# A change to a kernel

A Trainium2 kernel in raw Bass. Each change is traced through the code before it is run; then its result is given, and at the end why.

## The inputs

From the reference program:

~~~python
D_MODEL = 1024
BATCH = 1
SEQ = 256
DEPTH = 2
EPS = 1e-6
HEAD_DIM = 64
Q_BLOCK = 128
LRU_WIDTH = 512
LRU_BLOCKS = 8
LRU_BLOCK = LRU_WIDTH // LRU_BLOCKS
CONV_WIDTH = 4
LRU_C = 8.0
NSA_HEADS = 8
NSA_KV_GROUPS = 2
NSA_HPG = NSA_HEADS // NSA_KV_GROUPS
CMP_LEN = 32
CMP_STRIDE = 16
CMP_HIDDEN = 128
SLC_LEN = 64
SLC_TOPN = 8
WIN = 512
FORCE_SCORE = 1e4
DSA_HEADS = 16
DSA_KV_HEADS = 2
DSA_HPG = DSA_HEADS // DSA_KV_HEADS
IDX_HEADS = 8
IDX_DIM = 64
IDX_TOPK_MAX = 256
D_FF = -(-8 * D_MODEL // (3 * 256)) * 256
NSA_Q = NSA_HEADS * HEAD_DIM
NSA_KV = NSA_KV_GROUPS * HEAD_DIM
IN0_SIZES = (LRU_WIDTH, LRU_WIDTH, NSA_Q, NSA_KV, NSA_KV, NSA_KV, NSA_KV, NSA_KV, NSA_KV, NSA_HEADS * 3)
IN0 = sum(IN0_SIZES)
MIX0 = LRU_WIDTH + NSA_Q
IN1_SIZES = (DSA_HEADS * HEAD_DIM, DSA_KV_HEADS * HEAD_DIM, DSA_KV_HEADS * HEAD_DIM, IDX_HEADS * IDX_DIM, IDX_DIM, IDX_HEADS)
IN1 = sum(IN1_SIZES)
MIX1 = DSA_HEADS * HEAD_DIM
CTX_LEN = 256
GRID_W = 64
SGU_HEADS = 4
def setup_inputs(seed=0):
    out = dict(first_inputs(seed))
    for name, value in second_inputs(seed + 1).items():
        if name != "x":
            out[name + "_2"] = value
    return out
def setup_inputs(seed=0):
    import zlib
    import numpy as np
    out = dict(_drawn_inputs(seed))
    spreads = {}
    factors = {'l0_norm_mix': 3.662,
     'l0_norm_ffn': 3.116,
     'l0_mod_b': 3.351,
     'l0_conv_b': 5.316,
     'l0_lru_ba': 8.0,
     'l0_lru_bx': 8.0,
     'l0_cmp_pe_k': 6.521,
     'l0_cmp_w1_k': 2.673,
     'l1_norm_mix': 3.104,
     'l1_norm_ffn': 3.239,
     'l1_mod_b': 3.961,
     'ctx_2': 3.563,
     'b_ada_2': 4.067,
     'sgu_norm_2': 8.0,
     'b_sgu_2': 8.0,
     'q_lora_norm_2': 8.0,
     'kv_lora_norm_2': 8.0,
     'q_norm_2': 8.0,
     'k_norm_2': 8.0}
    for name, (base, spread) in spreads.items():
        noise = np.random.default_rng([zlib.crc32(name.encode()), seed]).standard_normal(out[name].shape)
        drawn = base * np.exp(spread * noise) if base else spread * noise
        out[name] = __import__('jax').numpy.asarray(drawn.astype(out[name].dtype))
    for name, factor in factors.items():
        out[name] = (out[name] * factor).astype(out[name].dtype)
    return out
~~~

## The kernel

This version passes the check below. Parts that the changes do not touch are left out, as marked.

~~~python
from contextlib import ExitStack
import numpy as np
import concourse.bass as bass
from concourse import mybir
F32 = mybir.dt.float32
ACT = mybir.ActivationFunctionType
ALU = mybir.AluOpType
X = mybir.AxisListType.X
P = 128
D = 1024
DC = D // P
T = 256
NT = T // P
F = 2816
FC = F // P
EPS = 1e-6
HD = 64
# ... lines 18 to 22 left out
CMP_LEN, CMP_STRIDE = 32, 16
# ... lines 24 to 27 left out
GE = P // CAP
# ... lines 29 to 55 left out
def ada(matrix, first=0, end=12):
    return [("ada", matrix, s) for s in range(first, end)]
ADA_AT = {
# ... lines 59 to 96 left out
    for layer in range(2):
# ... lines 98 to 106 left out
def program(nc, A):
    ctx = ExitStack()
    with ctx:
        def sb(name, cols):
            return ctx.enter_context(nc.sbuf_tensor(name, [P, cols], F32))
        def sem(name):
            return ctx.enter_context(nc.semaphore(name))
# ... lines 114 to 116 left out
        hT_ = sb("hT", DC * T)
        tab = sb("tab", C_ROPE - C_CAUSAL)
        ones = sb("ones", P)
# ... lines 120 to 124 left out
        small = sb("small", 232)
# ... lines 126 to 128 left out
        banks = [ctx.enter_context(nc.psum_tensor(f"bank{i}", [P, 512], F32)) for i in range(8)]
# ... lines 130 to 132 left out
        xT, cT, hT = v3(xT_, 0, DC, T), v3(cT_, 0, DC, T), v3(hT_, 0, DC, T)
# ... lines 134 to 148 left out
        MODO = [0, 48, 96, 192]
        def mod(matrix, seg, c, n=1, cond=0):
            if matrix < 2:
                o = MODO[matrix] + seg * 8 + c
                return mods[:, o:o + n]
            o = MODO[matrix] + (seg * 8 + c) * 2 + cond
            return mods[:, o:o + 2 * n - 1:2] if n > 1 else mods[:, o:o + 1]
# ... lines 156 to 159 left out
        for k, key in enumerate(pieces):
# ... lines 161 to 166 left out
        slot_of, before, landed, count = [], [], [], [0] * MOE_SLOTS
        freed = [-1] * SLOTS + [None] * (MOE_SLOTS - SLOTS)
        for k, key in enumerate(pieces):
# ... lines 170 to 183 left out
        slot_loaded = [sem(f"slot_loaded{i}") for i in range(MOE_SLOTS)]
        slots_released = sem("slots_released")
        loads, early_loads = sem("loads"), sem("early_loads")
        tab_loaded, x_loaded, ctx_loaded = sem("tab_loaded"), sem("x_loaded"), sem("ctx_loaded")
        row_loads = sem("row_loads")
        out_copied, stored = sem("out_copied"), sem("stored")
        pe_to_dve, dve_read = sem("pe_to_dve"), sem("dve_read")
        pe_to_act, act_read = sem("pe_to_act"), sem("act_read")
        pe_phase, act_phase, dve_phase = sem("pe_phase"), sem("act_phase"), sem("dve_phase")
        dve_chain, act_chain = sem("dve_chain"), sem("act_chain")
        dve_made_for_pe, act_made_for_pe = sem("dve_made_for_pe"), sem("act_made_for_pe")
# ... lines 195 to 202 stand in the diff
        ada_product_done = sem("ada_product_done")
        gu_ready, silu_ready, act_ready = sem("gate_up_ready"), sem("silu_ready"), sem("act_ready")
        acc_ready = sem("acc_ready")
        scores_ready, negmax_ready, exp_done = sem("scores_ready"), sem("negmax_ready"), sem("exp_done")
        probs_ready, turned, turned_copied = sem("probs_ready"), sem("turned"), sem("turned_copied")
        index_added = sem("index_added")
        gathered, xs_ready = sem("gathered"), sem("xs_ready")
        gu_done, hid_silu, hid_ready = sem("gu_done"), sem("hid_silu"), sem("hid_ready")
        hid_turned, hid_copied, y_ready, y_read = sem("hid_turned"), sem("hid_copied"), sem("y_ready"), sem("y_read")
        weights_ready, weights_turned = sem("weights_ready"), sem("weights_turned")
        spread_done, spread_added = sem("spread_done"), sem("spread_added")
# ... lines 214 to 272 left out
        yT = v3(scr, 0, DC, T)
# ... lines 274 to 276 left out
        actT = af.take(4, T)
# ... lines 278 to 320 left out
        xs = [ax.take(DC, P) for _ in range(2)]
# ... lines 322 to 334 left out
        def source(key):
# ... lines 336 to 358 left out
            if kind == "out":
                layer, half = key[1:]
# ... lines 361 to 403 left out
        def _(sp):
            sp.dma_start(tab[:, :], A["shape_tables"][:, C_CAUSAL:C_ROPE]).then_inc(tab_loaded, 16)
            sp.dma_start(tok_in[:, :, :], A["x"][0].rearrange("(t p) d -> p t d", p=P)).then_inc(x_loaded, 16)
            def load_small():
                o = 0
                for n in VEC_NAMES[2]:
                    sp.dma_start(vec_rows[o:o + VEC_ROWS[n], 2, :], vector_rows(n)).then_inc(loads, 16)
# ... lines 411 to 416 left out
                for i, n in enumerate(("l0_cmp_pe_k", "l0_cmp_pe_v")):
                    for j in range(2):
                        sp.dma_start(pe_rows[:, i * P + j * HD:i * P + j * HD + HD], A[n]).then_inc(loads, 16)
# ... lines 420 to 437 left out
            def load_ada(layer, first, end):
                pieces_ = ada_beside_ffn(layer)
                before = len(ada_ops[0]) if layer else 0
                for i in range(first, min(end, len(pieces_))):
                    if i == 0:
                        sp.wait_ge(slots_released, index[("out", layer, 0)][0] + 1)
                    if i >= ADA_SLOTS:
                        sp.wait_ge(ada_product_done,
# ... lines 446 to 449 left out
                    sp.dma_start(ada_slots[at % ADA_SLOTS], src).then_inc(ada_slot_loaded[at % ADA_SLOTS], 16)
            k = 0
            while k < len(pieces):
                key = pieces[k]
                if before[k] >= 0:
                    sp.wait_ge(slots_released, before[k] + 1)
                for (p0, p1), (o, n), src in source(key):
                    dst = slot(k)[p0:p1, o:o + n]
                    if len(src.shape) == 3:
                        dst = dst.rearrange("p (a b) -> p a b", a=src.shape[1])
                    sp.dma_start(dst, src).then_inc(slot_loaded[slot_of[k]], 16)
                if k in ada_at:
                    load_ada(*ada_at[k])
                k += 1
# ... lines 464 to 470 stand in the diff
                if key == ("mla", 0) \
                        and ("mla", 0) not in pieces[:k - 1]:
                    sp.wait_ge(ada_cols, ada_total)
                    for l in range(2):
                        sp.dma_start(v3(wrt, l * P, DC, NE),
# ... lines 476 to 478 left out
                if key == ("mla", 1) and pieces[k - 3][0] == "moe":
                    sp.wait_ge(slots_released, k - 2)
                    load_rows(1)
            sp.wait_ge(out_copied, DC // 2)
            sp.dma_start(A["out"][0].rearrange("(t p) d -> p t d", p=P), tok_in[:, :, :]).then_inc(stored, 16)
            sp.wait_ge(stored, 16)
# ... lines 485 to 490 stand in the diff
            return [(qt, cp, g) for qt in range(NT) for cp in range(4) for g in range(2)]
        def mla_units():
            return [(qt, h) for qt in range(NT) for h in range(MH)]
# ... lines 494 to 500 stand in the diff
            def mm(out, lhsT, rhs, start=True, stop=True, signal=None):
                ins = nc.tensor.matmul(out, lhsT, rhs, start=start, stop=stop, skip_group_check=True)
                if signal is not None:
                    ins.then_inc(signal, 1)
                elif owed:
                    owed.pop(0)
                    ins.then_inc(slots_released, 1)
                return ins
# ... lines 509 to 519 left out
            def from_dve():
                n["from_dve"] += 1
                pe.wait_ge(dve_made_for_pe, n["from_dve"])
            def from_act():
                n["from_act"] += 1
                pe.wait_ge(act_made_for_pe, n["from_act"])
            def bank_for_dve():
                k = n["dve"]
                n["dve"] += 1
                if k >= 2:
                    pe.wait_ge(dve_read, k - 1)
                return banks[k % 2]
            def bank_for_act():
                k = n["act"]
                n["act"] += 1
                if k >= 2:
                    pe.wait_ge(act_read, k - 1)
                if n["turned"] > n["columns_read"]:
                    pe.wait_ge(ada_read, n["turned"])
                    n["columns_read"] = n["turned"]
                return banks[2 + k % 2]
            def use(key):
                k = n["piece"]
                assert pieces[k] == key, (pieces[k], key)
                n["piece"] += 1
                pe.wait_ge(slot_loaded[slot_of[k]], landed[k])
                return slot(k)
            def release():
                owed.append(1)
            def settle():
# ... lines 550 to 577 stand in the diff
                k = n["ada"] - 1
                matrix, s = ada_log[-1]
                lo, m = (0, 1) if matrix < 2 else (1, 2)
                pe.wait_ge(ada_copied, k + 1)
# ... lines 582 to 586 left out
            def ada_pieces(keys, turn_last=True):
                for key in keys:
                    w = use(key).rearrange("p (c n) -> p c n", c=DC)
                    k = n["ada"]
                    if k >= 1:
                        pe.wait_ge(ada_copied, k)
                    if n["act"] > n["jobs_read"]:
                        pe.wait_ge(act_read, n["act"])
                        n["jobs_read"] = n["act"]
                    for c in range(DC):
                        j = c % 4
                        mm(banks[2][32 * j:32 * j + 32, :], csil[:, c, :], w[:, c, :], start=(c < 4),
                           stop=(c >= 4), signal=ada_rows if c == DC - 1 else None)
                    release()
                    if n["ada"] > n["turned"]:
                        ada_columns()
                        n["turned"] += 1
                    n["ada"] += 1
                    ada_log.append(key[1:])
                if turn_last and n["ada"] > n["turned"]:
                    ada_columns()
                    n["turned"] += 1
            def ada_sum(products):
# ... lines 610 to 613 left out
                if n["act"] > n["jobs_read"]:
                    pe.wait_ge(act_read, n["act"])
# ... lines 616 to 620 left out
            def ada_turn():
                k = n["ada"] - 1
                pe.wait_ge(ada_copied, k + 1)
                pe.wait_ge(ada_read, k)
                for j in range(4):
# ... lines 626 to 655 stand in the diff
                for s in range(steps):
                    nf = min(4, FC - 4 * s)
                    wg = use(("wg", layer, s))[:, 0:DC * nf * P].rearrange("p (c n) -> p c n", c=DC)
                    wu = use(("wu", layer, s))[:, 0:DC * nf * P].rearrange("p (c n) -> p c n", c=DC)
                    for k in range(nf):
                        f = 4 * s + k
                        b = banks[(f_base + f) % 2]
                        if f >= 2:
                            pe.wait_ge(act_ready, f_base + f - 1)
# ... lines 665 to 672 stand in the diff
                            mm(b[:, T:2 * T], wu[:, c, k * P:(k + 1) * P], hT[:, c, :],
                               start=(c == 0), stop=(c == DC - 1),
                               signal=gu_ready if c == DC - 1 else None)
                        if k > 0:
                            if k == 1:
                                wd = use(("wd", layer, s))[:, 0:nf * D].rearrange("p (c n) -> p c n", c=nf)
                            down(f - 1, wd, k - 1, False)
                        if f - 1 in done:
                            ada_sum(before + 32 * (done[f - 1] + 1))
                        if f - 2 in done:
                            ada_turn()
                    release()
                    release()
                    down(4 * s + nf - 1, wd, nf - 1, True)
                n["gu"] += FC
                settle()
# ... lines 689 to 720 left out
            b = bank_for_dve()
            for t in range(2):
                rows = sum(VEC_ROWS[m] for m in VEC_NAMES[t])
                turn(b[:, t * P:t * P + rows], vec_rows[0:rows, t, :], pe_to_dve if t else None)
            pe.wait_ge(x_loaded, 16)
            turn_stream(tok_in, bank_for_dve, pe_to_dve)
            from_dve()
            from_act()
            ada_pieces(ADA_AT["start"][:1], False)
            norm(hT)
            ada_pieces(ADA_AT["start"][1:])
            pe.wait_ge(loads, N_LOADS)
            b = bank_for_dve()
            turn(b[:, 0:third_rows], vec_rows[0:third_rows, 2, :])
            for i in range(2):
# ... lines 736 to 743 stand in the diff
            release()
            w = use(("in0", 0)).rearrange("p (c n) -> p c n", c=DC)
            for m in range(LC):
                b = bank_for_act()
                to_T(b[:, 0:T], w, m * P, P, signal=pe_to_act)
            release()
            w = use(("in0", 2)).rearrange("p (c n) -> p c n", c=DC)
# ... lines 751 to 835 left out
            def V(i, ptu):
# ... lines 837 to 844 left out
                for s, vt in enumerate((vs0, vw0)):
                    for k in range(nb):
                        last = s == 1 and k == nb - 1
                        mm(o, vt[:, k, lo:lo + HD], ptu[:, (s * nb + k) * P:(s * nb + k + 1) * P],
                           start=False, stop=last, signal=pe_to_dve if last and g else None)
# ... lines 850 to 863 stand in the diff
                to_T_halves(b[:, 0:T], wq, (m * HD, m * HD), pe_to_act if m % 2 else pe_to_dve)
            release()
            release()
            w = use(("in1", 2)).rearrange("p (c n) -> p c n", c=DC)
            w3 = use(("in1", 3))[:, 0:DC * 328].rearrange("p (c n) -> p c n", c=DC)
            b = bank_for_act()
            to_T(b[:, 0:T], w, 0, P, signal=pe_to_act)
# ... lines 871 to 910 left out
            def V1(i, ptu):
# ... lines 912 to 916 left out
                for s in range(2):
                    for k in range(nb):
                        last = k == nb - 1
                        mm(b[lo:lo + HD, s * P:(s + 1) * P], v1[:, k, lo:lo + HD],
                           ptu[:, (s * nb + k) * P:(s * nb + k + 1) * P], start=(k == 0), stop=last,
# ... lines 922 to 937 stand in the diff
                        to_T(banks[4][:, c * T:(c + 1) * T], w, 256 + c * P, P)
                w2 = use(("in2", layer, 2))[:, 0:DC * 192].rearrange("p (c n) -> p c n", c=DC)
                to_T_halves(banks[5][:, T:2 * T], (w2, w2), (P, P))
                to_T(banks[5][:, 0:T], w2, 0, P, signal=pe_made_for_act)
                if full_:
                    b = bank_for_dve()
# ... lines 944 to 1068 left out
                from_dve()
                release()
                release()
                attention(len(units2), S2, V2, lambda i: nk // P, pt2, pr2)
                mixed()
                out_proj([("out2", layer, 0), ("out2", layer, 1)], yT)
# ... lines 1075 to 1082 stand in the diff
                for t in range(NT):
                    to_tok(b[:, t * NE:(t + 1) * NE], wr, 0, NE, t, h=mhT, signal=pe_to_dve if t else None)
                def turn_tokens(t):
                    for half in range(2):
                        b = bank_for_act()
# ... lines 1088 to 1103 left out
            def experts(layer, streams):
# ... lines 1105 to 1148 left out
                for g in range(NG):
                    pe.wait_ge(xs_ready, n["xs"])
                    for kind in range(2):
                        for s4 in range(4):
                            w = use(("moe", layer, kind, g, s4)).rearrange("p (e s n) -> p e s n", e=GE, s=2)
                            for c2 in range(2):
                                c = 2 * s4 + c2
                                for i, s in enumerate(streams):
                                    for j in range(GE):
                                        last = c2 == 1 and i == ns - 1 and j == GE - 1
# ... lines 1159 to 1176 left out
                    for f in range(4):
                        w = use(("moe", layer, 2, g, f)).rearrange("p (e n) -> p e n", e=GE)
                        for i, s in enumerate(streams):
                            if f == 0:
                                pe.wait_ge(hid_copied, halves_ + g * ns + i + 1)
                            for half in range(2):
                                for j in range(GE):
                                    last = half == 1 and i == ns - 1 and j == GE - 1
# ... lines 1185 to 1203 left out
        def _(act):
# ... lines 1205 to 1211 left out
            def link(ins):
                n["chain"] += 1
                ins.then_inc(act_chain, 1)
                act.wait_ge(act_chain, n["chain"])
            def job():
                k = n["act"]
                n["act"] += 1
                act.wait_ge(pe_to_act, k + 1)
                return banks[2 + k % 2]
            def from_dve():
                n["from_dve"] += 1
                act.wait_ge(dve_made_for_act, n["from_dve"])
# ... lines 1224 to 1239 stand in the diff
                    act.wait_ge(xn_ready, n["xn"])
                    nc.scalar.activation(dst[:, c, :], xn_[:, c, :], ACT.Identity, bias=B(c),
                                         scale=scale(c) if scale else 1.0).then_inc(h_ready, 1)
            def norm(src, dst, xn_, B, std_, sq, chunks=True, scale=None):
                norm_sums(src, std_, sq, chunks)
                if B:
                    norm_shift(dst, xn_, B, scale)
            def ada_pieces(count):
                for _ in range(count):
                    k = n["ada"]
                    n["ada"] += 1
                    act.wait_ge(ada_rows, k + 1)
                    if k >= 2:
                        act.wait_ge(ada_cols, k - 1)
                    nc.scalar.copy(brow[:, (k % 2) * 512:(k % 2 + 1) * 512], banks[2][:, :])\
                        .then_inc(ada_copied, 1)
            def ffn(layer):
                done = ada_group_done(layer)
                preload(ACT.Silu)
                for f in range(FC):
                    k = n["gu"]
                    n["gu"] += 1
                    act.wait_ge(gu_ready, k + 1)
                    if f >= 2:
                        act.wait_ge(act_ready, k - 1)
                    nc.scalar.activation(sil[:, k % 2, :], banks[k % 2][:, 0:T], ACT.Silu)\
                        .then_inc(silu_ready, 1)
                    if f - 1 in done:
                        ada_pieces(1)
            def attention(N, segs, pr_, pt_, scale, nb_of, sums, negs, fill=0):
# ... lines 1270 to 1272 left out
                for i in range(N + 2):
                    if i >= 2:
                        u = u0 + i - 2
                        nb = nb_of(i - 2)
                        act.wait_ge(turned, u + 1)
                        nc.scalar.copy(pt_[:, u % 2, 0:nb * P], banks[6 + u % 2][:, 0:nb * P])\
                            .then_inc(turned_copied, 1)
                    if i < N:
# ... lines 1281 to 1284 left out
                        for s in range(segs):
                            ins = nc.scalar.activation(
                                pr_[:, u % 2, s * nk:(s + 1) * nk], banks[4 + u % 2][:, s * nk:(s + 1) * nk],
                                ACT.Exp, bias=negs[:, (u % 2) * 2 + s:(u % 2) * 2 + s + 1],
                                scale=scale_of(i),
# ... lines 1290 to 1387 left out
            def mixers(layer, stream):
                full_ = stream == 1 or layer == 0
                src = xT if stream else cT
                cond = 0 if stream else 1
# ... lines 1392 to 1403 left out
                nc.scalar.activation(lrs, lrs, ACT.Sqrt).then_inc(act_made_for_dve, 1)
                ms = small[:, 112:114]
                if full_:
                    b = job()
                    nc.scalar.activation(uT, b[:, :].rearrange("p (c t) -> p c t", c=2),
                                         ACT.Gelu_apprx_tanh).then_inc(act_read, 1)
                    b = job()
                    nc.scalar.activation(vg, b[:, :].rearrange("p (c t) -> p c t", c=2),
                                         ACT.Gelu_apprx_tanh).then_inc(act_read, 1)
                    act.wait_ge(act_read, n["act"])
# ... lines 1414 to 1418 left out
                for g in range(2):
                    b = banks[6 + g][:, :].rearrange("p (c t) -> p c t", c=2)
                    nc.scalar.activation(ksq[:, g], b, ACT.Square)
                    nc.scalar.activation(kTn[:, g::2, T * stream:T * stream + T], b, ACT.Identity,
                                         scale=vec("k_nope", layer))
                act.drain().then_inc(act_made_for_pe, 1)
                for t in range(NT):
                    b = job()
                    nc.scalar.copy(vv[:, 2 * stream + t, :], b[:, :]).then_inc(act_read, 1)
                if full_:
# ... lines 1429 to 1436 left out
                    nc.scalar.activation(qraw if stream else qTr, b, ACT.Identity,
                                         scale=vec("q_rope", layer)).then_inc(act_read, 1)
# ... lines 1439 to 1442 left out
                nc.scalar.activation(rk, rk, ACT.Sqrt)
                act.drain().then_inc(act_made_for_dve, 1)
                if full_:
                    from_dve()
                    nc.scalar.activation(rqs, rqs, ACT.Sqrt).then_inc(act_made_for_dve, 1)
                    units2 = mla_units()
                    nk = 2 * T if stream else T
                    attention(len(units2), 1, pr2, pt2, lambda i: rqs[:, i:i + 1], lambda i: nk // P, sums,
                              negs)
            def route(layer, stream):
                src = xT if stream else cT
                cond = 0 if stream else 1
                from_dve()
                norm(src, mhT, mxn, lambda c: mod(2 + layer, 3, c, 1, cond), mstd, mhT, False)
                from_dve()
                scores = small[:, 128:160] if stream == 0 else small[:, 200:232]
                nc.scalar.activation(scores, scores, ACT.Exp).then_inc(act_made_for_dve, 1)
                for t in range(NT):
                    for half in range(2):
                        b = job()
                        nc.scalar.copy(xtok[stream][:, t, half * 512:(half + 1) * 512], b[:, :]).then_inc(act_read, 1)
# ... lines 1464 to 1507 left out
        def _(dve):
# ... lines 1509 to 1516 left out
            def link(ins):
                n["chain"] += 1
                ins.then_inc(dve_chain, 1)
                dve.wait_ge(dve_chain, n["chain"])
            def job():
                k = n["dve"]
                n["dve"] += 1
                dve.wait_ge(pe_to_dve, k + 1)
                return banks[k % 2]
            def from_act():
                n["from_act"] += 1
                dve.wait_ge(act_made_for_dve, n["from_act"])
            tt, ts_, stt = nc.vector.tensor_tensor, nc.vector.tensor_scalar, nc.vector.scalar_tensor_tensor
# ... lines 1530 to 1542 stand in the diff
                        ins = tt(xn_[:, c, :], src[:, c, :], std_, ALU.mult)
                    else:
                        ins = stt(xn_[:, c, :], src[:, c, :], A_(c), std_, ALU.mult, ALU.mult)
                    if dst is not None:
                        ins.then_inc(xn_ready, 1)
            def norm(src, dst, xn_, std_, A_=None):
# ... lines 1549 to 1558 stand in the diff
                        ins.then_inc(x_ready, 1)
            def ada_pieces(keys):
                for _, matrix, s in keys:
                    n["ada"] += 1
                    dve.wait_ge(ada_cols, n["ada"])
                    if matrix < 2:
                        src, dst = banks[3][:, 0:4], mods[:, MODO[matrix] + 4 * s:MODO[matrix] + 4 * s + 4]
                        bias = vec(f"l{matrix}_mod_b", 4 * s, 4)
                    else:
                        src = banks[3][:, 0:8].rearrange("p (a b) -> p a b", b=2)
                        o = MODO[matrix] + 8 * s
                        dst = mods[:, o:o + 8].rearrange("p (a b) -> p a b", b=2)
                        bias = bc(vec("b_ada_2", (matrix - 2) * 48 + 4 * s, 4), 2, [P, 4, 2])
                    tt(dst, src, bias, ALU.add).then_inc(ada_read, 1)
                dve.wait_ge(ada_read, n["ada"])
# ... lines 1574 to 1578 left out
            def ada_batch(layer, first, end):
                for k in range(first, end):
                    i, matrix, s, cond, row, c = ada_ops[layer][k]
# ... lines 1582 to 1587 left out
                    acc = ada_acc[:, group % 2, row % 4, :]
# ... lines 1589 to 1597 left out
            def ada_group(layer, g):
                n["ada"] += 1
                dve.wait_ge(ada_cols, n["ada"])
                turned = banks[3][:, :].rearrange("p (j r) -> p j r", j=4)
                for _, matrix, s, cond, row, c in ada_ops[layer][32 * g:32 * g + 32]:
                    if c < DC - 1:
                        continue
                    if matrix < 2:
                        dst = mods[:, MODO[matrix] + 4 * s:MODO[matrix] + 4 * s + 4]
                        bias = vec(f"l{matrix}_mod_b", 4 * s, 4)
                    else:
                        dst = mods[:, MODO[matrix] + 8 * s + cond:MODO[matrix] + 8 * s + cond + 7:2]
                        bias = vec("b_ada_2", (matrix - 2) * 48 + 4 * s, 4)
                    ins = tt(dst, turned[:, :, 32 * (row % 4)], bias, ALU.add)
                ins.then_inc(ada_read, 1)
            def ffn(layer):
                done, upto = ada_group_done(layer), ada_upto(layer)
                n["ada_first"] = n["ada"]
                for f in range(FC):
                    k = n["gu"]
                    n["gu"] += 1
                    dve.wait_ge(silu_ready, k + 1)
                    tt(actT[:, f % 4, :], sil[:, k % 2, :], banks[k % 2][:, T:2 * T], ALU.mult)\
                        .then_inc(act_ready, 1)
                    ada_batch(layer, upto[f - 1] if f else 0, upto[f])
                    if f - 2 in done:
                        ada_group(layer, done[f - 2])
                n["groups"] += len(done)
                dve.wait_ge(ada_read, n["ada"])
            def attention(N, segs, pr_, scale, nb_of, sums, negs, gate, V, every, fill=()):
                u0 = n["unit"]
                rs = small[:, 94:98]
                for i in range(N + 3):
                    if i < N:
# ... lines 1632 to 1638 left out
                        if callable(scale):
                            ts_(ng, ng, scale(i), None, ALU.mult).then_inc(negmax_ready, 1)
                        else:
                            ts_(ng, ng, FLOOR, -scale, ALU.max, ALU.mult).then_inc(negmax_ready, 1)
# ... lines 1643 to 1664 left out
            negs, sums = small[:, 84:88], small[:, 88:92]
            rqs, neg_rqs = small[:, 120:128], small[:, 100:108]
            nc.vector.memset(halves[0:HD, 0:32], 1.0)
            nc.vector.memset(halves[0:HD, 32:64], 0.0)
            nc.vector.memset(halves[HD:P, 0:32], 0.0)
# ... lines 1670 to 1675 stand in the diff
            dve.drain().then_inc(dve_made_for_pe, 1)
            b = job()
            for t in range(2):
                rows = sum(VEC_ROWS[m] for m in VEC_NAMES[t])
                ins = nc.vector.tensor_copy(vecs[:, t * P:t * P + rows], b[:, t * P:t * P + rows])
            ins.then_inc(dve_read, 1)
            dve.drain().then_inc(dve_made_for_act, 1)
            for c in range(0, DC, 2):
                b = job()
                nc.vector.tensor_copy(xT[:, c:c + 2, :], b[:, :].rearrange("p (a b) -> p a b", a=2))\
                    .then_inc(dve_read, 1)
# ... lines 1687 to 1694 left out
            nc.vector.tensor_copy(peT, b[:, 384:448]).then_inc(dve_read, 1)
            dve.drain().then_inc(dve_made_for_act, 1)
            link(nc.vector.memset(axp[:, :, 0:3], 0.0))
            for m in range(LC):
                b = job()
                nc.vector.tensor_copy(axp[:, m, 3:], b[:, 0:T]).then_inc(dve_read, 1)
                dve.wait_ge(dve_read, n["dve"])
# ... lines 1702 to 1724 left out
            ts_(s_, s_, -8.0, None, ALU.mult).then_inc(dve_made_for_act, 1)
            for kv in range(2):
                b = job()
                src = b[:, :].rearrange("p (g b l) -> p g l b", g=2, l=CMP_STRIDE)
# ... lines 1729 to 1814 left out
            for t in range(NT):
# ... lines 1816 to 1832 left out
                src = idx[:, t, 0:nk]
                wk = work[:, t, 0:nk]
                for r in range(TOPK // 8):
                    link(nc.vector.max(m8, src))
                    link(nc.vector.match_replace(wk, m8, src, TAKEN))
                    src = wk
# ... lines 1839 to 1852 left out
            def mixers(layer, stream):
                full_ = stream == 1 or layer == 0
                src = xT if stream else cT
                cond = 0 if stream else 1
# ... lines 1857 to 1900 left out
                if full_:
# ... lines 1902 to 1905 left out
                    for c in range(2):
                        b = job()
                        nc.vector.tensor_copy(acs[:, :, c, :], b[:, :].rearrange("p (s n) -> p s n", s=2))\
                            .then_inc(dve_read, 1)
                from_act()
                nc.vector.reciprocal(rk, rk).then_inc(dve_made_for_pe, 1)
                if full_:
# ... lines 1913 to 1918 left out
                    nc.vector.tensor_copy(rqs.rearrange("p (t h) -> p t h", t=NT),
                                          b[:, 0:T].rearrange("p (t h r) -> p t h r", t=NT, h=MH)[:, :, :, 0])\
                        .then_inc(dve_read, 1)
                    dve.drain().then_inc(dve_made_for_act, 1)
                keys = slice(T * stream, T * stream + T)
                for g in range(2):
# ... lines 1925 to 1927 left out
                    half = slice(g * HD, (g + 1) * HD)
                    tt(kTr[half, :, keys], bc(krg[half], 1, [HD, 2, T]), spread[half], ALU.mult)\
                        .then_inc(dve_read, 1)
# ... lines 1931 to 1944 left out
                ins.then_inc(dve_read, 1)
# ... lines 1946 to 1949 left out
                if stream:
                    b = job()
                    bv = b[:, :].rearrange("p (c t) -> p c t", c=2)
                    tt(rb, bv, bc(sin, 1, [P, 2, T]), ALU.mult).then_inc(dve_read, 1)
                    dve.wait_ge(dve_read, n["dve"])
                    tt(qTr, ra, rb, ALU.add)
                dve.drain().then_inc(dve_made_for_pe, 1)
                for c in range(2):
                    b = job()
                    nc.vector.tensor_copy(yT[:, 2 + c, :], b[:, 0:T]).then_inc(dve_read, 1)
                units2 = mla_units()
                nk = 2 * T if stream else T
                def V2(i, b):
                    qt, h = units2[i]
                    nc.vector.tensor_copy(yT[:, 4 + h, qt * P:(qt + 1) * P], b[:, 0:P]).then_inc(dve_read, 1)
                attention(len(units2), 1, pr2, lambda i: neg_rqs[:, i:i + 1], lambda i: nk // P, sums, negs,
                          None, V2, 1)
                residual(src, lambda c: mod(2 + layer, 2, c, 1, cond), False)
            def route(layer, stream):
                src = xT if stream else cT
                cond = 0 if stream else 1
                link(scale_cols(8, 2 + layer, 4, cond))
                dve.drain().then_inc(dve_made_for_act, 1)
                norm(src, mhT, mxn, mstd, lambda c: ac(8, c))
                share = aff[stream]
                m2 = small[:, 100:102]
# ... lines 1976 to 1978 left out
                tt(share, lg, bc(m2, 2, [P, NT, NE]), ALU.subtract).then_inc(dve_read, 1)
# ... lines 1980 to 1987 left out
                nc.vector.memset(zrow, 0.0).then_inc(dve_read, 1)
# ... lines 1989 to 1999 left out
                for t in range(NT):
                    one = pm[stream][:, t, :].rearrange("p (e s) -> p e s", e=NE)
                    ins = tt(one, bc(iota1, 1, [P, NE, CAP]), bc(place[:, t, :], 2, [P, NE, CAP]), ALU.is_equal)
                    ins.then_inc((dve_read, dve_made_for_pe)[t], 1)
            def experts(layer, streams):
# ... lines 2005 to 2018 left out
                def add_spread(g):
                    for s in streams:
                        dst = (cT, xT)[s]
# ... lines 2022 to 2116 left out
~~~

## The check

Each version is built for the chip and then run in the instruction-level simulator with its race detector on. The run must end, and the outputs must be finite and agree with the reference within bounds. A version can fail by a data race, a semaphore race, a deadlock, NaN or inf, wrong values, a read of memory that it has not written, or a refusal by the build. The simulator fills memory that was never written with NaN and refuses most reads of bytes that still belong to an earlier tile.

## Change 1, to the kernel above

~~~diff
--- before.py
+++ after.py
@@ -195,8 +195,7 @@
         dve_made_for_act, act_made_for_dve = sem("dve_made_for_act"), sem("act_made_for_dve")
         pe_made_for_act, pe_made_for_dve = sem("pe_made_for_act"), sem("pe_made_for_dve")
         x_ready = sem("x_ready")
-        squares_ready, var_ready = sem("squares_ready"), sem("var_ready")
-        std_ready, xn_ready, h_ready = sem("std_ready"), sem("xn_ready"), sem("h_ready")
+        squares_ready, xn_ready, h_ready = sem("squares_ready"), sem("xn_ready"), sem("h_ready")
         ada_rows, ada_copied = sem("ada_rows"), sem("ada_copied")
         ada_cols, ada_read = sem("ada_cols"), sem("ada_read")
         ada_slot_loaded = [sem(f"ada_slot_loaded{i}") for i in range(ADA_SLOTS)]
@@ -464,7 +463,7 @@
                 if key == ("in0", 1):
                     load_small()
                 if key == ("in1", 3):
-                    sp.wait_ge(acc_ready, 8)
+                    sp.wait_ge(acc_ready, 16)
                     sp.wait_ge(ada_product_done, len(ada_ops[0]))
                     sp.dma_start(tok_in2[:, :, :], A["ctx_2"][0].rearrange("(t p) d -> p t d", p=P))\
                         .then_inc(ctx_loaded, 16)
@@ -485,6 +484,9 @@
         N_LOADS = 16 * (len(VEC_NAMES[2]) + 6 + 4 + 1)
         N_EARLY = 16 * (len(VEC_NAMES[0]) + len(VEC_NAMES[1]))
         LAYERS = 2
+        CHUNKS = (0, 2, 4, 6, 1, 3, 5, 7)
+        eps = small[:, 119:120]
+        std_written = []
         def nsa_units():
             return [(qt, c, g) for qt in range(NT) for c in range(4) for g in range(2)]
         def dsa_units():
@@ -494,7 +496,7 @@
         @block.tensor
         def _(pe):
             n = {"dve": 0, "act": 0, "columns_read": 0, "jobs_read": 0, "piece": 0, "phase": 0, "ln": 0, "unit": 0, "ada": 0, "gu": 0,
-                 "squares": 0, "h": 0, "turned": 0, "from_act": 0, "from_dve": 0, "moe_bank": 0, "xs": 0,
+                 "squares": 0, "h": 0, "fresh": False, "turned": 0, "from_act": 0, "from_dve": 0, "moe_bank": 0, "xs": 0,
                  "weights": 0, "spread": 0}
             ada_log = []
             owed = []
@@ -550,28 +552,55 @@
                 while owed:
                     owed.pop(0)
                     pe.drain().then_inc(slots_released, 1)
+            def sum_squares(b, sq, i):
+                n["squares"] += 1
+                pe.wait_ge(squares_ready, n["squares"])
+                mm(b[:, 0:T], ones[:, :], sq[:, CHUNKS[i], :], start=(i == 0), stop=(i == DC - 1),
+                   signal=pe_to_act if i == DC - 1 else None)
             def norm(sq, modulated=True):
-                b = bank_for_dve()
-                for c in range(DC):
-                    n["squares"] += 1
-                    pe.wait_ge(squares_ready, n["squares"])
-                    mm(b[:, 0:T], ones[:, :], sq[:, c, :], start=(c == 0), stop=(c == DC - 1),
-                       signal=pe_to_dve if c == DC - 1 else None)
+                b = bank_for_act()
+                for i in range(DC):
+                    sum_squares(b, sq, i)
                 if modulated:
                     n["h"] += 1
+                    n["fresh"] = True
+            def finish(parts, sq, modulated=True):
+                lag = 1 if len(parts) > 1 else 3
+                b = bank_for_act() if sq is not None else None
+                for i in range(DC + lag if sq is not None else DC):
+                    if i < DC:
+                        c = CHUNKS[i]
+                        for j, (lhs, rhs) in enumerate(parts):
+                            last = j == len(parts) - 1
+                            mm(banks[4 + c // 2][:, (c % 2) * T:(c % 2 + 1) * T], lhs[:, c * P:(c + 1) * P], rhs,
+                               start=False, stop=last, signal=acc_ready if last else None)
+                    if i == DC - 1:
+                        release()
+                    if sq is not None and i >= lag:
+                        sum_squares(b, sq, i - lag)
+                if sq is not None and modulated:
+                    n["h"] += 1
+                    n["fresh"] = True
             def wait_h(c):
                 pe.wait_ge(h_ready, (n["h"] - 1) * DC + c + 1)
+            def wait_fresh(c):
+                if n["fresh"]:
+                    wait_h(c)
+                    n["fresh"] = c < DC - 1
             def to_T(out, w, o, m, h=hT, signal=None):
                 for c in range(DC):
+                    wait_fresh(c)
                     mm(out, w[:, c, o:o + m], h[:, c, :], start=(c == 0), stop=(c == DC - 1),
                        signal=signal if c == DC - 1 else None)
             def to_T_halves(out, ws, offsets, signal=None):
                 for c in range(DC):
+                    wait_fresh(c)
                     for g in range(2):
                         mm(out[g * HD:(g + 1) * HD, :], ws[g][:, c, offsets[g]:offsets[g] + HD], hT[:, c, :],
                            start=(c == 0), stop=(c == DC - 1), signal=signal if c == DC - 1 and g else None)
             def to_tok(out, w, o, m, t, h=hT, signal=None):
                 for c in range(DC):
+                    wait_fresh(c)
                     mm(out, h[:, c, t * P:(t + 1) * P], w[:, c, o:o + m], start=(c == 0),
                        stop=(c == DC - 1), signal=signal if c == DC - 1 else None)
             def ada_columns():
@@ -626,30 +655,31 @@
                     turn(banks[3][:, j * P:(j + 1) * P], brow[:, (k % 2) * 512 + j * P:(k % 2) * 512 + (j + 1) * P],
                          ada_cols if j == 3 else None)
                 n["turned"] += 1
-            def accumulate(out_bank0, lhs, rhs, first, last):
+            def accumulate(lhs, rhs, first):
                 for c in range(DC):
-                    b = banks[out_bank0 + c // 2]
-                    mm(b[:, (c % 2) * T:(c % 2 + 1) * T], lhs[:, c * P:(c + 1) * P], rhs,
-                       start=first and c % 2 == 0, stop=last,
-                       signal=acc_ready if last and c % 2 else None)
+                    mm(banks[4 + c // 2][:, (c % 2) * T:(c % 2 + 1) * T], lhs[:, c * P:(c + 1) * P], rhs,
+                       start=first and c % 2 == 0, stop=False)
             def mixed():
                 pe.wait_ge(dve_read, n["dve"])
                 pe.wait_ge(exp_done, n["unit"])
                 pe.wait_ge(turned_copied, n["unit"])
-            def out_proj(keys, y):
-                for half, key in enumerate(keys):
-                    w = use(key).rearrange("p (c n) -> p c n", c=4)
-                    for k in range(4):
-                        accumulate(4, w[:, k, :], y[:, half * 4 + k, :], half == 0 and k == 0,
-                                   half == 1 and k == 3)
-                    release()
-            def ffn(layer):
+            def out_proj(keys, y, sq=None):
+                w = use(keys[0]).rearrange("p (c n) -> p c n", c=4)
+                for k in range(4):
+                    accumulate(w[:, k, :], y[:, k, :], k == 0)
+                release()
+                w = use(keys[1]).rearrange("p (c n) -> p c n", c=4)
+                finish([(w[:, k, :], y[:, 4 + k, :]) for k in range(4)], sq)
+            def ffn(layer, modulated):
                 steps = -(-F // 512)
                 done = ada_group_done(layer)
                 before = len(ada_ops[0]) if layer else 0
                 def down(f, wdp, k, rel):
                     pe.wait_ge(act_ready, f_base + f + 1)
-                    accumulate(4, wdp[:, k, :], actT[:, f % 4, :], f == 0, f == FC - 1)
+                    if f == FC - 1:
+                        finish([(wdp[:, k, :], actT[:, f % 4, :])], hT, modulated)
+                        return
+                    accumulate(wdp[:, k, :], actT[:, f % 4, :], f == 0)
                     if rel:
                         release()
                 f_base = n["gu"]
@@ -665,8 +695,7 @@
                         elif f == 0:
                             pe.wait_ge(dve_read, n["dve"])
                         for c in range(DC):
-                            if f == 0:
-                                wait_h(c)
+                            wait_fresh(c)
                             mm(b[:, 0:T], wg[:, c, k * P:(k + 1) * P], hT[:, c, :], start=(c == 0),
                                stop=(c == DC - 1))
                         for c in range(DC):
@@ -736,8 +765,6 @@
                 turn(b[:, 384 + i * 32:416 + i * 32], pe_rows[:, i * P:(i + 1) * P],
                      pe_to_dve if i == 1 else None)
             w = use(("in0", 1)).rearrange("p (c n) -> p c n", c=DC)
-            for c in range(DC):
-                wait_h(c)
             for m in range(LC):
                 b = bank_for_dve()
                 to_T(b[:, 0:T], w, m * P, P, signal=pe_to_dve)
@@ -850,14 +877,10 @@
             ada_pieces(ADA_AT["lru"])
             attention(len(units), S, V, lambda i: 2 * (units[i][0] + 1), pt, pr, ADA_AT["attention0"])
             mixed()
-            out_proj([("out", 0, 0), ("out", 0, 1)], yT)
+            out_proj([("out", 0, 0), ("out", 0, 1)], yT, hT)
             settle()
-            norm(hT)
-            ffn(0)
-            norm(hT)
+            ffn(0, True)
             ada_pieces(ADA_AT["norm1"])
-            for c in range(DC):
-                wait_h(c)
             wq = [use(("in1", s)).rearrange("p (c n) -> p c n", c=DC) for s in range(2)]
             for m in range(8):
                 b = bank_for_act() if m % 2 else bank_for_dve()
@@ -922,16 +945,12 @@
                            signal=pe_to_dve if last and s and g else None)
             attention(len(units1), S1, V1, lambda i: 2 * (units1[i][0] + 1), pt1, pr1)
             mixed()
-            out_proj([("out", 1, 0), ("out", 1, 1)], yT)
+            out_proj([("out", 1, 0), ("out", 1, 1)], yT, hT)
             settle()
-            norm(hT)
-            ffn(1)
-            norm(hT, False)
+            ffn(1, False)
             def mixers(layer, stream):
                 full_ = stream == 1 or layer == 0
                 norm(hT)
-                for c in range(DC):
-                    wait_h(c)
                 if full_:
                     w = use(("in2", layer, 1)).rearrange("p (c n) -> p c n", c=DC)
                     for c in range(2):
@@ -1075,8 +1094,6 @@
                 settle()
             def route(layer, stream):
                 norm(mhT)
-                for c in range(DC):
-                    wait_h(c)
                 pe.wait_ge(row_loads, 32)
                 wr = v3(wrt, layer * P, DC, NE)
                 b = bank_for_dve()
@@ -1224,16 +1241,15 @@
             def preload(function):
                 nc.scalar.activation(small[:, 118:119], ones[:, 0:1], function)
             def norm_sums(src, std_, sq, chunks=True):
-                k = n["ln"]
-                n["ln"] += 1
-                for c in range(DC):
+                preload(ACT.Sqrt)
+                for c in CHUNKS:
                     if chunks:
                         n["x"] += 1
                         act.wait_ge(x_ready, n["x"])
                     nc.scalar.activation(sq[:, c, :], src[:, c, :], ACT.Square).then_inc(squares_ready, 1)
-                preload(ACT.Sqrt)
-                act.wait_ge(var_ready, k + 1)
-                nc.scalar.activation(std_, std_, ACT.Sqrt).then_inc(std_ready, 1)
+                b = job()
+                nc.scalar.activation(std_, b[:, 0:T], ACT.Sqrt, bias=eps, scale=1.0 / D).then_inc(act_read, 1)
+                std_written.append(n["act"])
             def norm_shift(dst, xn_, B, scale=None):
                 for c in range(DC):
                     n["xn"] += 1
@@ -1530,13 +1546,9 @@
             def bc(ap, axis, shape):
                 return ap.unsqueeze(axis).to_broadcast(shape)
             def norm_root(std_):
-                k = n["ln"]
+                dve.wait_ge(act_read, std_written[n["ln"]])
                 n["ln"] += 1
-                b = job()
-                ts_(std_, b[:, 0:T], 1.0 / D, EPS, ALU.mult, ALU.add).then_inc(var_ready, 1)
-                dve.wait_ge(std_ready, k + 1)
-                nc.vector.reciprocal(std_, std_).then_inc(dve_read, 1)
-                dve.wait_ge(dve_read, n["dve"])
+                link(nc.vector.reciprocal(std_, std_))
             def norm_scale(src, dst, xn_, std_, A_):
                 for c in range(DC):
                     if A_ is None:
@@ -1549,10 +1561,9 @@
                 norm_root(std_)
                 norm_scale(src, dst, xn_, std_, A_)
             def residual(dst, gate, normed=True):
-                for c in range(DC):
-                    if c % 2 == 0:
-                        n["acc"] += 1
-                        dve.wait_ge(acc_ready, n["acc"])
+                for c in CHUNKS:
+                    n["acc"] += 1
+                    dve.wait_ge(acc_ready, n["acc"])
                     ins = stt(dst[:, c, :], banks[4 + c // 2][:, (c % 2) * T:(c % 2 + 1) * T], gate(c),
                               dst[:, c, :], ALU.mult, ALU.add)
                     if normed:
@@ -1670,6 +1681,7 @@
             nc.vector.memset(halves[HD:P, 32:64], 1.0)
             nc.vector.memset(csil_[:, :], 0.0)
             nc.vector.memset(ones[:, :], 1.0)
+            nc.vector.memset(eps, EPS)
             dve.wait_ge(tab_loaded, 16)
             nc.vector.tensor_reduce(selector[:, 0:3], ident.rearrange("p (j i) -> p i j", j=4)[:, 0:3, :],
                                     X, ALU.add)
~~~

### Trace

1. Hunks in order.
 - Semaphores `var_ready` and `std_ready` go.
 - SP's `acc_ready` wait before the `tok_in2` load goes from 8 to 16.
 - New `CHUNKS`, `eps = small[:, 119:120]` and the Python list `std_written`.
 - PE `norm` moves from banks 0/1 (`bank_for_dve`) to banks 2/3 (`bank_for_act`). `sum_squares`, `finish`, `wait_fresh` are new.
 - `accumulate` loses its signals. `out_proj` and the last `down` end in `finish`, which signals `acc_ready` once per chunk instead of once per bank.
 - Separate `norm` calls and `wait_h` loops go.
 - ACT `norm_sums` preloads Sqrt first, takes a job, and writes `std_` from PSUM with bias `eps`.
 - DVE `norm_root` waits on `act_read` and does only the reciprocal. `residual` follows `CHUNKS`, with one wait per chunk.
 - DVE memsets `eps`.

2. SP count. Formerly each projection gave 4 increments of `acc_ready`, so 8 meant the end of `ffn(0)`. Now `out_proj` gives 8 and `ffn(0)` gives 8, so 16 is the same point. `residual` does `n["acc"] += 1` eight times per call, which matches. This closes.

3. `eps`. Column 119 lies beside preload's 118 and before `rqs` at 120:128; `small` has 232 columns. Other uses of column 119 could only be in left-out lines. The memset stands before `dve.drain().then_inc(dve_made_for_pe, 1)`. PE's `from_dve()` precedes its first `norm`, whose last matmul increments `pe_to_act`, and ACT reads `eps` only after `job()`. The write is ordered. A [P,1] SBUF bias with an immediate scale is legal for ACTIVATE, and sqrt(sum/1024 + eps) equals the former arithmetic.

4. `std_written`. The ACT block is traced before the DVE block, so the list is full when DVE indexes it with `n["ln"]`. ACT appends `n["act"]` after its job; the activation itself raises `act_read` to that value, and DVE waits for it. DVE no longer calls `job()` and no longer increments `dve_read` there, so PE's `n["dve"]` stays matched. `link` covers the reciprocal before `norm_scale` reads it.

5. `std_` written by ACT instead of DVE: can DVE still be reading the former value? With chunks, the sum needs all eight `squares_ready`, each after an `x_ready` from DVE's later `residual`. `route` has `from_dve()` first, behind a DVE drain. The corresponding lines of `mixers` are left out.

6. Start: can the ones-matmul overwrite ada rows in bank 2? PE does `ada_pieces(ADA_AT["start"][:1], False)`, writing `banks[2]`, then `bank_for_act()`. If `n["act"]` is 0, that is `banks[2]` too; `n["turned"]` is 0, and nothing there waits on `ada_copied`. If ACT copies the piece before `norm_sums`, the `squares_ready` wait orders it, since the ACT queue is FIFO. If it copies afterwards, the first piece is spoiled. ACT's start-up is left out, so this remains open. The later ada piece waits for `act_read`, so the reverse direction is closed.

7. `finish` with squares, four parts, lag 1. i=0 writes bank 4 columns 0:256 (c=0) and raises `acc_ready`; i=1 writes bank 5, then `sum_squares(0)`; i=2 bank 6, sum 1; i=3 bank 7, sum 2. At i=4, c=1 goes to bank 4 columns 256:512. DVE's read of c=0 ended before `x_ready`, hence before the first `squares_ready`, which PE has already met. i=7 (bank 7) needs chunk 3, met at i=4. Closed.

8. One part, lag 3 (`ffn`). Sum 0 runs after i=3, so i=4 may reuse bank 4; sum 1 after i=4 frees bank 5, and sum 3 after i=6 frees bank 7. A lag of 3 is just enough. ACT's squares go into `hT`; PE's gate and up reads of `hT` precede the `acc_ready` matmul, and the Trainium skill's TensorE page states that matmuls start and complete in program order. Closed.

9. Releases: in the last `down`, two are owed and every accumulating matmul carries a signal, so the first pop is at `sum_squares(0)`. The third is appended at i=7. Sums 0 to 6 carry no signal, so three are popped, and `settle()` takes any remainder. SP is only delayed; the squares need no weight slot.

10. `finish` without squares. `mixers` still calls `out_proj([("out2", layer, 0), ("out2", layer, 1)], yT)`, so `sq` is None, the loop runs `DC` trips and neither `sum_squares` nor any other wait stands inside it. At i=0, bank 4 columns 0:256 complete and `acc_ready` rises. DVE's `residual(src, ..., False)` waits for exactly that one and reads `banks[4][:, 0:256]`. PE goes on through banks 5, 6, 7 and at i=4 writes `banks[4][:, 256:512]`. Does anything make that write wait for the DVE read? `mixed()` runs before the projection and covers only earlier jobs; the `use` of the second weight piece precedes `finish`. `release()` comes at i=7. No semaphore from DVE is waited on between i=0 and i=4. The same gap holds for banks 5, 6 and 7 at i=5, 6, 7.

11. Did the former code have this gap? It signalled `acc_ready` only `if last and c % 2`, when both halves of a bank were complete, and DVE waited at even c, so no later PE write met the bank being read. The change removes that protection. The columns differ, but the skill's PSUM page states that a TensorE write and a VectorE read in one bank and quadrant collide even at disjoint columns, and that the guard must be by bank and quadrant. Twelve matmuls of 256 columns lie between signal and reuse, so DVE may usually be finished; that is timing, not order.

12. `wait_fresh`: `norm` and modulated `finish` set the flag, and the first `to_T`, `to_T_halves`, `to_tok` or gate matmul waits chunk by chunk and clears it at c=7. `h_ready` rises in natural order, as `norm_scale` and `norm_shift` do. `ffn(1, False)` leaves the flag clear. Closed.

13. The Sqrt preload reads `ones` before the first squares. ACT's earlier waits are left out; the drain after the memset is available to it, but which wait comes first cannot be read.

14. Weighing. The counts, `eps`, `std_`, releases and both squared forms of `finish` close. Step 6 is open on unseen ACT order. The printed fault is step 10: each second-model output projection lets PE write the other half of a PSUM bank while DVE's read is unordered with it. The forecast is a PSUM bank conflict reported as a data race, with doubt because the distance of four chunks may keep the accesses apart in time.

Verdict before the run: it fails with a data race (chance of passing: 42 in 100).

### Result

The version failed with a data race.

~~~text
PsumBankConflict: PSUM bank conflict (core 0): PE WRITE(bank4) and the earlier DVE READ(bank4) both use PSUM bank 4, partitions 0-31, and nothing orders them: the earlier instruction is DVE instruction #1158 and engine PE is only synchronized with DVE instructions through #1157.
Prior Instruction I-10247 : DVE TensorScalarPtr wait:S[acc_ready]>=33 out=[dt.float32@ctxT_set:[[2048, 128], [1, 256]]] in=[dt.float32@bank4_set:[[512, 128], [1, 256]], dt.float32@mods_set+129:[[288, 128], [1, 1]], dt.float32@ctxT_set:[[2048, 128], [1, 256]]] op0=AluOpType.mult reverse0=False op1=AluOpType.add reverse1=False apply_transpose=False is_tensor_scalar_addr=False is_scalar_tensor_tensor=True is_tensor_tensor_scan=False negate_second_output=False 
Current Instruction I-3870 :  PE Matmult out=[dt.float32@bank4_set+256:[[512, 128], [1, 256]]] in=[dt.float32@scr_set+1024:[[22528, 128], [1, 256]], dt.float32@ring_set+8320:[[24576, 128], [1, 128]]] start_tensor_calc=False stop_tensor_calc=False tile_size=(128, 128) tile_position=(0, 0) 
~~~

## Trying a fix

Step 10 found it: `acc_ready`>=33, the first signal after four projections of eight, releases I-10247's read of bank 4, unordered with I-3870's write at column 256. Repair: with `normed` False, `residual` waits for all eight signals, because no semaphore reports its reads to PE.

~~~diff
--- before.py
+++ after.py
@@ -1562,4 +1562,6 @@
                 norm_scale(src, dst, xn_, std_, A_)
             def residual(dst, gate, normed=True):
+                if not normed:
+                    dve.wait_ge(acc_ready, n["acc"] + DC)
                 for c in CHUNKS:
                     n["acc"] += 1
~~~

The eighth signal follows the last write to banks 4 to 7, so no half is written under a read. `finish` without squares waits for nothing from DVE, so the new wait cannot deadlock, and the counts stay at eight per projection. The remaining risk lies later: the second model's norms now use banks 2 and 3, and their order behind the experts' left-out bank uses has not been tested by the failed run. A pass is likelier than not. Chance of passing: 77 in 100.

The patched version gave wrong values.

~~~text
output 0 (1, 256, 1024): relative error 1.323e+00 (under 2e-2 is asked for); farthest at (0, 19, 570): -8.695435523986816 for 24.2093448638916
~~~

### A second try, on top of the first

The bank conflict is gone; a second fault it hid now shows. The message gives only output 0's error, so its place rests on the code. Step 6 left it open: `ada_pieces(ADA_AT["start"][:1], False)` puts rows in `banks[2]`, then `norm(hT)`, moved to `bank_for_act()`, gets `banks[2]` too, since `n["act"]` is 0. Nothing there waits for `ada_copied`. ACT's start-up is left out; it likely runs `norm_sums` before its copies. Then the sum replaces columns 0 to 255 before ACT copies the rows: ordered, hence no race, but modulation columns become sums of squares. The norm must use the bank before any rows do. A wait on `ada_copied` would deadlock in that order; running the norm first suffices, because `ada_pieces` then waits for `act_read`.

~~~diff
--- before.py
+++ after.py
@@ -756,7 +756,6 @@
             from_dve()
             from_act()
-            ada_pieces(ADA_AT["start"][:1], False)
             norm(hT)
-            ada_pieces(ADA_AT["start"][1:])
+            ada_pieces(ADA_AT["start"])
             pe.wait_ge(loads, N_LOADS)
             b = bank_for_dve()
~~~

With the norm first, its sum is read before `act_read` lets any row into bank 2, and every row is copied before the next piece. Piece order and the job and column counts stay the same. If ACT instead copies the first piece before its squares, the new order deadlocks, and the wrong values had another source, such as column 119 of `small` being reused on a left-out line. The silent overwrite fits the result better. Chance of passing: 72 in 100.

The patched version passed the check.

The second run shows the conflict gone, the third that the reorder alone ended the wrong values; the patched version was not run on a chip. Both faults are cured, and the pass bears out the guess at ACT's left-out order. "The norm must use the bank before any rows do" is too strong: another bank would serve. Given up: DVE's reads beside the unnormed projection's last chunks, and the first ada piece before the norm.

## Why change 1 failed

The rule that decides the first fault is the PSUM page's, as step 11 gives it: guard by bank and quadrant. The former signal, raised only for full banks, kept it on every path; per-chunk signals keep it only where the squares make PE wait.

The second fault has another rule. A race detector asks whether two accesses are ordered, not whether the order keeps the data. PE wrote the first piece's rows and then the norm's sum in its own order, and ACT's copy came after both, so nothing was unordered and columns 0 to 255 of the rows were lost. A bank taken from a rotation may be overwritten only once every reader of what it holds is done. A wait such as `ada_copied` can see to that; here that wait would deadlock against ACT's order, so with that order kept the norm had to come before the rows or stand in another bank. Before the change the norm stood in banks 0 and 1, away from the rows.

On a chip the first harm is real whenever the accesses overlap: by that page the hardware does not arbitrate, raises `PSUM_COLLISION`, and readers mostly get wrong data. Whether they overlap in time was not run.

The trace in hindsight. Steps 10 and 11 hold and decided the first failure. Step 14 was right to forecast a bank conflict reported as a data race. Its doubt from the distance of four chunks did not bear on that report: the message says that nothing orders the two accesses, and distance in time is not order.

Steps 3, 5, 6 and 13 rested in part on left-out lines. Step 6 was right to stay open, and the runs settle it: with the conflict cured the values were wrong, and moving `norm(hT)` before the first piece was enough to pass. An ACT copy placed before the squares would deadlock the patched version, so ACT copies afterwards. Since the reorder alone cured the values, the norm did share `banks[2]` with the rows. Step 14 left this as a doubt beside the printed fault; it was a second fault, hidden because the first one stopped the run.

To carry over. When a change signals parts of a PSUM bank separately and returns to that bank later, check every call path, including the one without the optional work, for an order between the reader's access and each other TensorE write to that bank and quadrant, whatever the columns: either the write waits for the reader, or, as in the first patch, the reader waits for the last write. When it moves work to other banks, check also that what they hold has been read: an ordered overwrite raises no race.
